# A change to a kernel

A Trainium2 kernel in Tile. Each change is traced through the code before it is run; then its result is given, and at the end why.

## The inputs

From the reference program:

~~~python
D_MODEL = 1024
BATCH = 1
SEQ = 256
DEPTH = 2
N_MIXERS = 2
N_HEADS = 16
HEAD_DIM = 64
ATTN_WIDTH = N_HEADS * HEAD_DIM
NSA_KV_GROUPS = 4
NSA_Q_PER_GROUP = N_HEADS // NSA_KV_GROUPS
CMP_BLOCK = 32
CMP_STRIDE = 16
CMP_HIDDEN = 2 * HEAD_DIM
SLC_BLOCK = 64
SLC_TOPK = 16
WINDOW = 512
FORCE_SCORE = 1.0e4
NSA_IN_COLS = ATTN_WIDTH + 6 * NSA_KV_GROUPS * HEAD_DIM + 3 * N_HEADS
FOX_IN_COLS = 3 * ATTN_WIDTH + N_HEADS
FOX_F_BIAS_INIT = 3.0
Q_BLOCK = 128
ROPE_THETA = 10000.0
PEER_HEADS = 8
PEER_N_KEYS = 128
PEER_N_EXPERTS = PEER_N_KEYS * PEER_N_KEYS
PEER_QUERY_DIM = 256
PEER_TOPK = 16
PEER_TOKEN_CHUNK = 128
RMS_EPS = 1e-6
NEG_INF = -1e30
kernel_name = 'hybrid_nsa_fox_peer'
~~~

The reference program's inputs, by name, type and shape:

~~~text
x: float32 [1, 256, 1024]
l0_attn_norm: float32 [1024]
l0_w_in: float32 [1024, 2608]
l0_cmp_pe_k: float32 [4, 32, 64]
l0_cmp_w1_k: float32 [4, 32, 64, 128]
l0_cmp_w2_k: float32 [4, 128, 64]
l0_cmp_pe_v: float32 [4, 32, 64]
l0_cmp_w1_v: float32 [4, 32, 64, 128]
l0_cmp_w2_v: float32 [4, 128, 64]
l0_w_out: float32 [1024, 1024]
l0_ffn_norm: float32 [1024]
l0_peer_wq: float32 [1024, 2048]
l0_peer_keys: float32 [8, 2, 128, 128]
l0_peer_u: float32 [16384, 1024]
l0_peer_v: float32 [16384, 1024]
l1_attn_norm: float32 [1024]
l1_w_in: float32 [1024, 3088]
l1_f_bias: float32 [16]
l1_w_out: float32 [1024, 1024]
l1_ffn_norm: float32 [1024]
l1_peer_wq: float32 [1024, 2048]
l1_peer_keys: float32 [8, 2, 128, 128]
l1_peer_u: float32 [16384, 1024]
l1_peer_v: float32 [16384, 1024]
final_norm: float32 [1024]
~~~

## The kernel

This version passes the check below. Parts that the changes do not touch are left out, as marked.

~~~python
import numpy as np
from contextlib import ExitStack
import concourse.bass as bass
import concourse.tile as tile
from concourse import mybir
from concourse._compat import with_exitstack
F32 = mybir.dt.float32
F32R = mybir.dt.float32r
F16 = mybir.dt.float16
BF16 = mybir.dt.bfloat16
U32 = mybir.dt.uint32
AF = mybir.ActivationFunctionType
ALU = mybir.AluOpType
AX = mybir.AxisListType
P = 128
S = 256
D = 1024
NB = 128
NEG = -1.0e30
FMIN = -3.0e38
GSC = 32768.0
EPS = 1e-6
RSK = 0.703952253
G0 = 20
NE = 64
LC = 16384
CAND_N = [16, 8, 5, 4, 3, 2, 2, 2]
CAND_START = [0, 16, 24, 29, 33, 36, 38, 40] + list(range(42, 50))
NCAND = 50
NSA_TILES = [(0, 512), (512, 512), (1024, 512), (1536, 512), (2048, 256), (2304, 304)]
FOX_TILES = [(0, 512), (512, 512), (1024, 512), (1536, 512), (2048, 512), (2560, 512)]
@with_exitstack
def body(ctx, tc, A, out):
    nc = tc.nc
    V, ACT, PE, GP, SP = nc.vector, nc.scalar, nc.tensor, nc.gpsimd, nc.sync
    const = ctx.enter_context(tc.tile_pool(name="const", bufs=1))
    arena = const.tile([P, LC], F32, name="arena")
    xh = const.tile([P, 8, S], F32R, name="xh")
    xl = const.tile([P, 8, S], F32R, name="xl")
    ident = const.tile([P, P], F32, name="ident")
    identb = const.tile([P, P], BF16, name="identb")
    maskb = const.tile([P, P], BF16, name="maskb")
    iota = const.tile([P, P, 4], F16, name="iota")
    dram = ctx.enter_context(tc.tile_pool(name="dram", bufs=1, space=bass.MemoryType.DRAM))
    big = ctx.enter_context(tc.tile_pool(name="big", bufs=1))
    ustr = ctx.enter_context(tc.tile_pool(name="ustr", bufs=2))
    vst = ctx.enter_context(tc.tile_pool(name="vst", bufs=2))
    sm = ctx.enter_context(tc.tile_pool(name="sm", bufs=2))
    ps = ctx.enter_context(tc.tile_pool(name="ps", bufs=2, space=bass.MemoryType.PSUM))
    def view(v, shape):
        if len(shape) > 1:
            names = "abcde"[:len(shape)]
            v = v.rearrange("p (" + " ".join(names) + ") -> p " + " ".join(names),
                            **{k: s for k, s in zip(names[1:], shape[1:])})
        return v
    def ar(off, *shape, dt=None):
        v = arena[:, off:off + int(np.prod(shape))]
        return view(v.bitcast(dt) if dt is not None else v, shape)
    cnt = [0]
    def tl(pool, tag, shape, dt=F32, bufs=2):
        cnt[0] += 1
        t = pool.tile([P] + list(shape), dt, tag=tag, bufs=bufs, name=f"{tag}_{cnt[0]}")
        return t
    def pst(tag, bufs=2):
        return tl(ps, tag, [512], bufs=bufs)
    def smt(tag, shape, dt=F32, bufs=2):
        return tl(sm, tag, shape, dt, bufs)
    def t4k(*shape, dt=F32):
        return tl(vst, "vhl", shape, dt, 3)
    def t2k(*shape, dt=F32):
        return tl(vst, "vraw", shape, dt, 3)
    HB = 10240
    h = ar(HB, 2, D)
    h_dram = tl(dram, "hd", [2, D], bufs=1)
    def h_out():
        SP.dma_start(h_dram, h)
    def h_in(src=None):
        SP.dma_start(h, h_dram if src is None else src)
    xsrc = A["x"].rearrange("(t p) d -> p t d", p=P)
    for tt in range(2):
        SP.dma_start(h[:, tt], xsrc[:, tt])
    ACT.dma_start(ident, A["ident"])
    V.tensor_copy(identb, ident)
    GP.iota(iota, pattern=[[1, P], [0, 4]], base=0, channel_multiplier=0, allow_small_or_imprecise_dtypes=True)
    mtmp = t2k(P)
    ACT.dma_start(mtmp, A["cmask"])
    V.tensor_copy(maskb, mtmp)
    def split(raw, hi, lo, eng=None):
        ACT.copy(hi, raw)
        (eng or V).tensor_tensor(lo, raw, hi.bitcast(F32), ALU.subtract)
    def rstd_of(tt, junk):
        ss = smt("ss", [2])
        for nh in range(2):
            ACT.activation(junk[:, nh * 512:nh * 512 + 512], h[:, tt, nh * 512:nh * 512 + 512], AF.Square, accum_out=ss[:, nh:nh + 1])
        w, wk, y0, a, z, e, p = (smt(f"r{i}", [1]) for i in range(7))
        sh = smt("sh", [1], U32)
        V.tensor_scalar(w, ss[:, 0:1], ss[:, 1:2], EPS * D, ALU.add, ALU.add)
        V.tensor_scalar(sh, w.bitcast(U32), 1, None, ALU.logical_shift_right)
        V.tensor_scalar(y0.bitcast(U32), sh, -1.0, float(0x5F1FFFF9), ALU.mult, ALU.add)
        V.tensor_scalar(wk, w, RSK * RSK, None, ALU.mult)
        V.tensor_scalar(a, y0, y0, w, ALU.mult, ALU.mult)
        V.tensor_scalar(z, a, -2.38924456, y0, ALU.add, ALU.mult)
        V.tensor_scalar(e, z, z, wk, ALU.mult, ALU.mult)
        V.tensor_scalar(p, e, 0.375, -1.25, ALU.mult, ALU.add)
        V.tensor_scalar(p, p, e, 1.875, ALU.mult, ALU.add)
        rs = smt("rs", [1])
        V.tensor_scalar(rs, p, z, -RSK * float(D) ** 0.5, ALU.mult, ALU.mult)
        return rs
    def gain_in(gi):
        g = t4k(D)
        SP.dma_start(g, A["gains"][gi:gi + 1, :].broadcast_to((P, D)))
        return g
    def norm_T(tt, gain, y_off):
        y = ar(y_off + tt * D, D)
        rs = rstd_of(tt, y)
        for nh in range(2):
            cs = slice(nh * 512, nh * 512 + 512)
            V.scalar_tensor_tensor(y[:, cs], h[:, tt, cs], rs, gain[:, cs], ALU.mult, ALU.mult)
            pt = pst("h")
            for c in range(4):
                PE.transpose(pt[:, c * P:(c + 1) * P], y[:, (nh * 4 + c) * P:(nh * 4 + c + 1) * P], ident)
            for c in range(0, 4, 2):
                src = pt[:, c * P:(c + 2) * P].rearrange("p (c t) -> p c t", c=2)
                cc = nh * 4 + c
                hi = xh[:, cc:cc + 2, tt * P:(tt + 1) * P]
                ACT.copy(hi, src)
                V.tensor_tensor(xl[:, cc:cc + 2, tt * P:(tt + 1) * P], src, hi.bitcast(F32), ALU.subtract)
    ring = [0]
    def w_half(HL, src, n, eng=None):
        i = ring[0] % 3
        ring[0] += 1
        raw = ar(i * 2048, 4, 512)[:, :, :n]
        hi = view(HL[:, i * 4096:i * 4096 + 2048], (4, 512))[:, :, :n]
        lo = view(HL[:, i * 4096 + 2048:i * 4096 + 4096], (4, 512))[:, :, :n]
        SP.dma_start(raw, src)
        for c in range(0, 4, 2):
            split(raw[:, c:c + 2], hi[:, c:c + 2], lo[:, c:c + 2], eng)
        return hi, lo
    def proj_mm(o, n, half, tt, sh, sl, wh, wl):
        tsl = slice(tt * P, (tt + 1) * P)
        for c in range(4):
            cc = half * 4 + c
            PE.matmul(o[:, :n], sh[:, cc, tsl], wh[:, c], start=cc == 0, stop=False)
            PE.matmul(o[:, :n], sh[:, cc, tsl], wl[:, c], start=False, stop=False)
            PE.matmul(o[:, :n], sl[:, cc, tsl], wh[:, c], start=False, stop=cc == 7)
    def proj_tok(HL, src, n, sh, sl, between=None, first=False):
        o = [pst("m", bufs=4), pst("m", bufs=4)]
        halves = [src[:, half * 4:half * 4 + 4, :] for half in range(2)]
        if first:
            ws = [w_half(HL, x, n, GP) for x in halves]
            for tt in range(2):
                for half in range(2):
                    proj_mm(o[tt], n, half, tt, sh, sl, *ws[half])
            return o
        for half in range(2):
            wh, wl = w_half(HL, halves[half], n)
            for tt in range(2):
                proj_mm(o[tt], n, half, tt, sh, sl, wh, wl)
            if between:
                between()
        return o
    def out_proj(HL, w, oh, ol, gi):
        gain = gain_in(gi)
        o = [[pst("m", bufs=4) for _ in range(2)] for _ in range(2)]
        half_in = lambda i: w_half(HL, w[i // 2][:, i % 2 * 4:i % 2 * 4 + 4, :], 512)
        ws = [half_in(0)]
        for tt in range(2):
            proj_mm(o[tt][0], 512, 0, tt, oh, ol, *ws[0])
        ws += [half_in(i) for i in range(1, 4)]
        for tt in range(2):
            for i in range(1, 4):
                proj_mm(o[tt][i // 2], 512, i % 2, tt, oh, ol, *ws[i])
            for nh in range(2):
                hs = h[:, tt, nh * 512:(nh + 1) * 512]
                V.tensor_tensor(hs, o[tt][nh], hs, ALU.add)
            norm_T(tt, gain, 0)
        h_out()
    def nsa():
        HL = tl(big, "E", [16384], F32R, 1)
        oh = view(HL[:, 12288:14336], (8, S))
        ol = view(HL[:, 14336:16384], (8, S))
        TOK, XO, SO = 10240, 12288, 14336
        qT = ar(6144, 8, S)
        kT = ar(8192, 2, 2, S)
        vt = ar(9216, 2, 2, 256)
        tok = ar(TOK, 2, 2, 4, P)
        X = ar(XO, 2, 16, 4, 16)
        small = ar(SO, 2048)
        gates = small[:, 0:96].rearrange("p (t c) -> p t c", t=2)
        kcT = small[:, 96:128].rearrange("p (g c) -> p g c", g=2)
        vc = small[:, 128:192]
        pe2 = small[:, 192:320].rearrange("p (k g j) -> p k g j", k=2, g=4)
        mc = small[:, 320:384].rearrange("p (k t c) -> p k t c", k=2, t=2)
        w2 = small[:, 384:896].rearrange("p (k g d) -> p k g d", k=2, g=4)
        hidb = small[:, 1024:1536].rearrange("p (k d) -> p k d", k=4)
        tabs = small[:, 1536:2048].rearrange("p (i t e) -> p i t e", i=4, t=2)
        SP.dma_start(tabs, A["rope"])
        SP.dma_start(pe2, A["pe2"])
        SP.dma_start(mc, A["mcmp"])
        SP.dma_start(w2, A["w2"])
        wsrc = {}
        for off, n in NSA_TILES:
            wsrc[off] = A["w_in0"][:, off * 8:(off + n) * 8].rearrange("p (c n) -> p c n", c=8)
        def rope(src, nh, ti, tt, dst, dup=1):
            s3 = src.rearrange("p (h e) -> p h e", e=64)
            ab = t4k(2, 512)
            a = ab[:, 0, :nh * 64].rearrange("p (h e) -> p h e", e=64)
            b = ab[:, 1, :nh * 64].rearrange("p (h e) -> p h e", e=64)
            cs = tabs[:, 2 * ti, tt, :]
            sn = tabs[:, 2 * ti + 1, tt, :]
            V.tensor_tensor(a, s3, cs.unsqueeze(1).broadcast_to((P, nh, 64)), ALU.mult)
            V.tensor_tensor(b[:, :, :32], s3[:, :, 32:], sn[:, :32].unsqueeze(1).broadcast_to((P, nh, 32)), ALU.mult)
            V.tensor_tensor(b[:, :, 32:], s3[:, :, :32], sn[:, 32:].unsqueeze(1).broadcast_to((P, nh, 32)), ALU.mult)
            if dup == 1:
                V.tensor_tensor(dst, a, b, ALU.add)
            else:
                d4 = dst.rearrange("p h (u e) -> p h u e", u=2)
                for u in range(2):
                    V.tensor_tensor(d4[:, :, u], a, b, ALU.add)
        o = proj_tok(HL, wsrc[0], 512, xh, xl, first=True)
        for tt in range(2):
            rope(o[tt][:, :256], 4, 1, tt, tok[:, tt, 0], dup=2)
            t4 = tok[:, tt, 1].rearrange("p g (u e) -> p g u e", u=2)
            for u in range(2):
                ACT.copy(t4[:, :, u], o[tt][:, 256:512].rearrange("p (g e) -> p g e", e=64))
        o = proj_tok(HL, wsrc[512], 512, xh, xl)
        for tt in range(2):
            kf = t2k(4, P)
            rope(o[tt], 8, 1, tt, kf.rearrange("p b (u e) -> p (b u) e", u=2))
            pt = pst("g")
            for b in range(4):
                PE.transpose(pt[:, b * P:(b + 1) * P], kf[:, b], ident)
            ACT.copy(kT.rearrange("p g b t -> p b g t")[:, :, :, tt * P:(tt + 1) * P],
                     pt.rearrange("p (b g t) -> p b g t", b=2, g=2))
        for kv in range(2):
# ... lines 236 to 287 left out
        def q_tile(qi, off):
            o = proj_tok(HL, wsrc[off], 512, xh, xl, step)
            for tt in range(2):
                qf = t2k(4, P)
                rope(o[tt], 8, 0, tt, qf.rearrange("p b (u e) -> p (b u) e", u=2))
                pt = pst("g")
                for b in range(4):
                    PE.transpose(pt[:, b * P:(b + 1) * P], qf[:, b], ident)
                ACT.copy(qT[:, qi * 4:qi * 4 + 4, tt * P:(tt + 1) * P], pt.rearrange("p (b t) -> p b t", b=4))
        q_tile(0, 1024)
        q_tile(1, 1536)
        o = proj_tok(HL, wsrc[2048], 256, xh, xl, step)
        for tt in range(2):
            ACT.copy(vt[:, tt, 0], o[tt][:, :256])
        o = proj_tok(HL, wsrc[2304], 304, xh, xl, step)
        for tt in range(2):
            ACT.copy(vt[:, tt, 1], o[tt][:, :256])
            ACT.activation(gates[:, tt], o[tt][:, 256:304], AF.Sigmoid)
        step()
        pc = ar(XO, 2, 16, 32)
        pcT = ar(XO + 1024, 4, S)
        GP.memset(ar(XO, 1024), 0.0)
        for tt in range(2):
            p3 = pc[:, tt, :, :15]
            for s in range(2):
                sc = pst("h")
                s3 = sc[:, :P].rearrange("p (i c) -> p i c", c=16)
                for j in range(8):
# ... lines 316 to 337 left out
        for j in range(8):
# ... lines 339 to 341 left out
            for qt in range(2):
                K = P * (qt + 1)
# ... lines 344 to 377 left out
            for b in range(2):
                for s in range(2):
                    rows = slice(64 * s, 64 * s + 64)
                    g = g01 + 2 * s
                    gs = slice(64 * g, 64 * g + 64)
                    PE.matmul(po[rows, :S], vt[:, 0, b, gs], PT0[:, s, b, :], start=False, stop=False, tile_position=(0, 64 * s))
                    PE.matmul(po[rows, P:S], vt[:, 1, b, gs], PT1[:, s, b, :], start=False, stop=b == 1, tile_position=(0, 64 * s))
            ACT.copy(oh[:, j], po[:, :S])
            V.tensor_tensor(ol[:, j], po[:, :S], oh[:, j].bitcast(F32), ALU.subtract)
        h_in(xsrc)
        out_proj(HL, A["w_out0"], oh, ol, 1)
    def fox():
        HL = tl(big, "E", [16384], F32R, 1)
        oh = view(HL[:, 12288:14336], (8, S))
        ol = view(HL[:, 14336:16384], (8, S))
        qa = ar(6144, 16, S)
        ka = ar(10240, 16, S)
        vt = ar(14336, 2, D)
        wsrc = [A["w_in1"][:, off * 8:(off + n) * 8].rearrange("p (c n) -> p c n", c=8) for off, n in FOX_TILES]
        for nh in range(2):
            o = proj_tok(HL, wsrc[4 + nh], 512, xh, xl, first=nh == 0)
            for tt in range(2):
                ACT.copy(vt[:, tt, nh * 512:(nh + 1) * 512], o[tt])
        wf = t2k(8, 16)
        wfh = view(HL[:, 12288:12416], (8, 16))
        wfl = view(HL[:, 12416:12544], (8, 16))
        fb = smt("fb", [1], bufs=1)[:16]
        SP.dma_start(wf, A["w_f1"])
        SP.dma_start(fb, A["f_bias"])
        split(wf, wfh, wfl)
        pf = pst("h")
        for c in range(8):
            PE.matmul(pf[:16, :S], wfh[:, c], xh[:, c], start=c == 0, stop=False)
            PE.matmul(pf[:16, :S], wfh[:, c], xl[:, c], start=False, stop=False)
            PE.matmul(pf[:16, :S], wfl[:, c], xh[:, c], start=False, stop=c == 7)
        lf = [t4k(4, S)[:16], t2k(S)[:16]]
        lt = [lf[0][:, i] for i in range(4)] + [lf[1]]
        fx, z, s_, s2, pl = lt
        V.tensor_scalar(fx, pf[:16, :S], fb, None, ALU.add)
        ACT.activation(z, fx, AF.Abs)
        ACT.activation(z, z, AF.Exp, scale=-1.0)
        V.tensor_scalar(s_, z, 2.0, None, ALU.add)
        V.reciprocal(s_, s_)
        V.tensor_tensor(s_, z, s_, ALU.mult)
# ... lines 422 to 437 left out
        for ti in range(4):
            isq = ti < 2
            dst = qa if isq else ka
            o = [pst("m", bufs=4) for _ in range(4)]
            for half in range(2):
                wh, wl = w_half(HL, wsrc[ti][:, half * 4:half * 4 + 4, :], 512)
                for b in range(4):
                    bs = slice(b * P, (b + 1) * P)
                    for c in range(4):
                        cc = half * 4 + c
                        PE.matmul(o[b][:, :S], wh[:, c, bs], xh[:, cc], start=cc == 0, stop=False)
                        PE.matmul(o[b][:, :S], wh[:, c, bs], xl[:, cc], start=False, stop=False)
                        PE.matmul(o[b][:, :S], wl[:, c, bs], xh[:, cc], start=False, stop=cc == 7)
            for b in range(4):
                hd = ((ti % 2) * 4 + b) * 2
                sc = 0.125 if isq else 1.0
                ACT.activation(dst[0:64, hd], o[b][0:64, :S], AF.Copy, scale=sc)
                V.tensor_scalar(dst[0:64, hd + 1], o[b][64:128, :S], sc, None, ALU.mult)
        for j in range(8):
            PTt = t4k(768)
            PT0 = view(PTt[:, :512], (2, S))
            PT1 = view(PTt[:, 512:], (2, P))
            for qt in range(2):
                K = P * (qt + 1)
# ... lines 462 to 483 left out
                if qt:
                    ACT.copy(PT1, pt[:, S:].rearrange("p (s q) -> p s q", s=2))
            po = pst("h")
            for s in range(2):
                rows = slice(64 * s, 64 * s + 64)
                hs = slice(64 * (2 * j + s), 64 * (2 * j + s) + 64)
                PE.matmul(po[rows, :S], vt[:, 0, hs], PT0[:, s, :], start=True, stop=False, tile_position=(0, 64 * s))
                PE.matmul(po[rows, P:S], vt[:, 1, hs], PT1[:, s, :], start=False, stop=True, tile_position=(0, 64 * s))
            ACT.copy(oh[:, j], po[:, :S])
            V.tensor_tensor(ol[:, j], po[:, :S], oh[:, j].bitcast(F32), ALU.subtract)
        h_in()
        out_proj(HL, A["w_out1"], oh, ol, 3)
    def load_split(src, eng=None):
        raw = tl(ustr, "raw", [8, P], bufs=3)
        SP.dma_start(raw, src)
        parts = []
        for hf in range(2):
            hi = tl(ustr, "hi", [4, P], F32R, 4)
            lo = tl(ustr, "lo", [4, P], F32R, 4)
            split(raw[:, 4 * hf:4 * hf + 4], hi, lo, eng)
            parts.append((hi, lo))
        return parts
    def feat_block(parts):
        o = pst("h")
        for c in range(8):
            hi, lo = parts[c // 4]
            PE.matmul(o[:, :S], hi[:, c % 4], xh[:, c], start=c == 0, stop=False)
            PE.matmul(o[:, :S], hi[:, c % 4], xl[:, c], start=False, stop=False)
            PE.matmul(o[:, :S], lo[:, c % 4], xh[:, c], start=False, stop=c == 7)
        return o
    def peer(li):
        wq, keysd, uT, vd = A[f"wq{li}"], A[f"keys{li}"], A[f"u{li}"], A[f"v{li}"]
        T0 = 0
        keys = ar(T0 + 2048, 16, P)
        SP.dma_start(keys, keysd)
        gte = tl(big, "E", [NE, S], F32, 1)
        gtl = ar(0, NB - NE, S)
        off = T0 + 4096
        top = ar(off, 2, 8, 2, 16)
# ... lines 523 to 527 left out
        SB = off
# ... lines 529 to 531 left out
        QT_ = off
        off += 3 * 256
        def scores(b, qT):
            pscore = pst("g")
            for tt in range(2):
                PE.matmul(pscore[:, tt * P:(tt + 1) * P], qT[:, tt * P:(tt + 1) * P], keys[:, b], start=True, stop=True)
            sb = ar(SB + (b % 4) * 256, 2, P)
            ACT.copy(sb, pscore[:, :S].rearrange("p (t k) -> p t k", t=2))
            for tt in range(2):
                s2 = ar(S2 + ((2 * b + tt) % 4) * 128, P)
                V.max(topf[:, tt, b, 0:8], sb[:, tt])
                V.max_index(idx[:, tt, b, 0:8], topf[:, tt, b, 0:8], sb[:, tt])
                V.match_replace(s2, topf[:, tt, b, 0:8], sb[:, tt], FMIN)
                V.max(topf[:, tt, b, 8:16], s2)
                V.max_index(idx[:, tt, b, 8:16], topf[:, tt, b, 8:16], s2)
        last = None
        for b in range(16):
            pq = feat_block(load_split(wq[b], GP))
            if last is not None:
                scores(b - 1, last)
            last = ar(QT_ + (b % 3) * 256, S)
            ACT.copy(last, pq[:, :S])
        scores(15, last)
        st16 = ar(off, 128).bitcast(F16)
        off += 128
        jt16 = ar(off, 128).bitcast(F16)
        off += 128
        SP.dma_start(ar(off, 512), A["jtab"])
        V.tensor_copy(st16, ar(off, 512)[:, :256])
        V.tensor_copy(jt16, ar(off, 512)[:, 256:])
# ... lines 562 to 586 left out
        for tt in range(2):
# ... lines 588 to 632 left out
        def finish(tt):
            pt = pst("g")
            PE.transpose(pt[:, 0:P], i12[:, tt, 0].rearrange("p h k -> p (h k)"), ident)
            PE.transpose(pt[:, P:2 * P], i12[:, tt, 1].rearrange("p h k -> p (h k)"), ident)
            PE.transpose(pt[:, 2 * P:3 * P], gf[:, tt].rearrange("p h k -> p (h k)"), ident)
            ts = slice(tt * P, (tt + 1) * P)
            ACT.copy(hkT[:, 0:3, ts], pt[:, 0:3 * P].rearrange("p (a t) -> p a t", a=3))
            V.tensor_tensor(hkT[:, 3, ts], pt[:, 2 * P:3 * P], hkT[:, 2, ts], ALU.subtract)
        def gate_group(t0, n, lo, hi, tag, bufs, alloc):
            w = hi - lo
            pg = pst(tag, bufs)
# ... lines 644 to 657 left out
        def gates_late(t0):
            pv = gate_group(t0, 8, NE, NB, "m", 4, lambda: t4k(256, 4, dt=F16))
            ACT.activation(gtl[:, :, t0:t0 + 8], pv, AF.Copy, scale=1.0 / GSC)
# ... lines 661 to 667 left out
        acc = [[pst("m", bufs=4) for _ in range(2)] for _ in range(2)]
        def v_gate(g):
            gh = tl(vst, "gh", [S], F32R, 3)
            gl = tl(vst, "gl", [S], F32R, 3)
            split(g, gh, gl)
            return gh, gl
        def v_half(b, nh):
            raw = t2k(512)
            SP.dma_start(raw, vd[b * P:(b + 1) * P, nh * 512:(nh + 1) * 512])
            vhl = t4k(2, 512, dt=F32R)
            split(raw, vhl[:, 0], vhl[:, 1])
            return vhl[:, 0], vhl[:, 1]
        def v_whole(b):
            return load_split(vd[b * P:(b + 1) * P, :].rearrange("p (c n) -> p c n", n=P))
        def v_mm(tt, nh, gg, vv, first=False, last=False):
            ts = slice(tt * P, (tt + 1) * P)
            (gh, gl), (vh, vl) = gg, vv
            PE.matmul(acc[tt][nh], gh[:, ts], vh, start=first, stop=False)
            PE.matmul(acc[tt][nh], gh[:, ts], vl, start=False, stop=False)
            PE.matmul(acc[tt][nh], gl[:, ts], vh, start=False, stop=last)
        for i in range(NB - NE + 1):
# ... lines 689 to 693 left out
            if i > 0:
                gg = v_gate(gtl[:, i - 1])
                for nh in range(2):
                    vv = v_half(NE + i - 1, nh)
                    for tt in range(2):
                        v_mm(tt, nh, gg, vv, first=i == 1)
            if i % 2 == 0 and i < 64:
                t0 = i * 4
                pv = gate_group(t0, 8, 0, NE, "g", 2, lambda: tl(vst, "oh", [256, 4], F16, 2))
                ge = gte[:, :, t0:t0 + 8]
                V.scalar_tensor_tensor(ge, pv, 1.0 / GSC, ge, ALU.mult, ALU.mult)
        h_in()
        gain = gain_in(2) if li == 0 else None
        if li == 1:
            gain = t4k(D)
            SP.dma_start(gain, A["final_norm"].broadcast_to((P, D)))
        for b in range(NE - 3):
            gg = v_gate(gte[:, b])
            vv = v_whole(b)
            for nh in range(2):
                for tt in range(2):
                    v_mm(tt, nh, gg, vv[nh])
        tail = []
        for b in range(NE - 3, NE):
            gg = v_gate(gte[:, b])
            tail.append((gg, v_whole(b) if b > NE - 3 else [v_half(b, nh) for nh in range(2)]))
        for tt in range(2):
            for nh in range(2):
                for i, (gg, vv) in enumerate(tail):
                    v_mm(tt, nh, gg, vv[nh], last=i == 2)
            for nh in range(2):
                hs = h[:, tt, nh * 512:(nh + 1) * 512]
                V.tensor_tensor(hs, acc[tt][nh], hs, ALU.add)
            if li == 0:
                norm_T(tt, gain, 6144)
            else:
                y = ar(6144 + tt * D, D)
                rs = rstd_of(tt, y)
                for nh in range(2):
                    cs = slice(nh * 512, nh * 512 + 512)
                    V.scalar_tensor_tensor(y[:, cs], h[:, tt, cs], rs, gain[:, cs], ALU.mult, ALU.mult)
                    SP.dma_start(out[tt * P:(tt + 1) * P, cs], y[:, cs])
        if li == 0:
            h_out()
    gain0 = gain_in(0)
    for tt in range(2):
        norm_T(tt, gain0, 14336)
    nsa()
    peer(0)
    fox()
    peer(1)
def _half_tiles(w, tiles):
    r = w.reshape(8, P, -1).transpose(1, 0, 2)
    return np.concatenate([r[:, :, o:o + n].reshape(P, 8 * n) for o, n in tiles], axis=1)
def _arrange(inp):
    a = {}
    a["x"] = inp["x"].reshape(S, D)
    a["gains"] = np.stack([inp[k] for k in ("l0_attn_norm", "l0_ffn_norm", "l1_attn_norm", "l1_ffn_norm")])
    a["final_norm"] = inp["final_norm"].reshape(1, D)
    a["ident"] = np.eye(P, dtype=np.float32)
    ii = np.arange(P)
    a["cmask"] = np.where(ii[None, :] <= ii[:, None], 0.0, NEG).astype(np.float32)
    inv = (np.float32(10000.0) ** (-np.arange(32, dtype=np.float32) / np.float32(32))).astype(np.float32)
    ang = (np.arange(S, dtype=np.float32)[:, None] * inv[None, :]).astype(np.float32)
    cs, sn = np.cos(ang).astype(np.float32), np.sin(ang).astype(np.float32)
    cc = np.concatenate([cs, cs], 1)
    sg = np.concatenate([-sn, sn], 1)
    tabs = np.stack([cc * np.float32(0.125), sg * np.float32(0.125), cc, sg])
    a["rope"] = tabs.reshape(4, 2, P, 64).transpose(2, 0, 1, 3)
    hd = np.arange(64)
    kv = lambda i, g: 1024 + (i * 4 + g) * 64 + hd
    pair_heads = [((j // 4 + 2 * s) * 4 + j % 4) for j in range(8) for s in range(2)]
    cols = [kv(0, g) for g in range(4)] + [kv(1, g) for g in range(4)]
    cols += [kv(2, g) for g in (0, 2, 1, 3)] + [kv(4, g) for g in (0, 2, 1, 3)]
    cols += [hh * 64 + hd for hh in pair_heads]
    cols += [kv(3, g) for g in range(4)] + [kv(5, g) for g in range(4)]
    cols += [np.array([1024 + 1536 + b * 16 + g * 4 + r for r in range(4) for g in range(4)]) for b in range(3)]
    cols = np.concatenate(cols)
    a["w_in0"] = _half_tiles(inp["l0_w_in"][:, cols], NSA_TILES)
    rows = np.concatenate([hh * 64 + hd for hh in pair_heads])
    wo = lambda w: w.reshape(8, P, 2, 512).transpose(2, 1, 0, 3)
    a["w_out0"] = wo(inp["l0_w_out"][rows])
    a["w_out1"] = wo(inp["l1_w_out"])
    pk = lambda p: p.reshape(4, 16, 2, 64).transpose(2, 3, 0, 1).reshape(P, 4, 16)
    a["pe2"] = np.stack([pk(inp["l0_cmp_pe_k"]), pk(inp["l0_cmp_pe_v"])], 1)
    w1 = lambda w: w.reshape(4, 16, 2, 64, P).transpose(2, 3, 1, 0, 4).reshape(P, 16, 4, P)
    a["w1"] = np.stack([w1(inp["l0_cmp_w1_k"]), w1(inp["l0_cmp_w1_v"])])
    a["w2"] = np.stack([inp["l0_cmp_w2_k"].transpose(1, 0, 2), inp["l0_cmp_w2_v"].transpose(1, 0, 2)], 1)
    t = np.arange(S).reshape(2, P)
    c = np.arange(16)
    ok = (16 * c[None, None, :] + 31 <= t[:, :, None]).transpose(1, 0, 2)
    a["mcmp"] = np.stack([np.where(ok, 0.0, NEG), ok], 1).astype(np.float32)
    a["w_in1"] = _half_tiles(inp["l1_w_in"][:, :3072], FOX_TILES)
    a["w_f1"] = inp["l1_w_in"][:, 3072:].reshape(8, P, 16).transpose(1, 0, 2)
    a["f_bias"] = inp["l1_f_bias"].reshape(16, 1)
    j = np.repeat(np.arange(16), 16)
    a["jtab"] = np.broadcast_to(np.concatenate([np.array(CAND_START)[j], j]).astype(np.float32), (P, 512))
    for li in range(2):
        p = f"l{li}_peer_"
        a[f"wq{li}"] = inp[p + "wq"].reshape(8, P, 16, P).transpose(2, 1, 0, 3)
        a[f"keys{li}"] = inp[p + "keys"].reshape(16, P, P).transpose(2, 0, 1)
        a[f"u{li}"] = inp[p + "u"].reshape(NB, P, 8, P).transpose(0, 3, 2, 1)
        a[f"v{li}"] = inp[p + "v"]
    return {k: np.ascontiguousarray(np.asarray(x)) for k, x in a.items()}
def kernel(**inputs):
    import concourse.bacc as _bacc
    from concourse.bass_utils import run_bass_kernel_spmd as _run
    arrays = _arrange({k: np.asarray(x) for k, x in inputs.items()})
    nc = _bacc.Bacc("TRN2", target_bir_lowering=False, num_devices=1)
    A = {k: nc.dram_tensor(f"in_{k}", x.shape, mybir.dt.from_np(x.dtype), kind="ExternalInput").ap()
         for k, x in arrays.items()}
    out = nc.dram_tensor("out_0_dram", (S, D), F32, kind="ExternalOutput").ap()
    with tile.TileContext(nc) as tc:
        body(tc, A, out)
    r = _run(nc, [{f"in_{k}": x for k, x in arrays.items()}], core_ids=[0])
    return r.results[0]["out_0_dram"].reshape(1, S, D)
~~~

## The check

Each version is built for the chip and then run in the instruction-level simulator with its race detector on. The run must end, and the outputs must be finite and agree with the reference within bounds. A version can fail by a data race, a semaphore race, a deadlock, NaN or inf, wrong values, a read of memory that it has not written, or a refusal by the build. The simulator fills memory that was never written with NaN and refuses most reads of bytes that still belong to an earlier tile. Tile gives a tile its slot at its first write; tiles of one tag take their slots in the order in which the code first writes them, while other ready work may be reordered; a deadlock over slots is found when the kernel is built.

## Change 1, to the kernel above

~~~diff
--- before.py
+++ after.py
@@ -77,21 +77,23 @@
     def h_in(src=None):
         SP.dma_start(h, h_dram if src is None else src)
     xsrc = A["x"].rearrange("(t p) d -> p t d", p=P)
-    for tt in range(2):
-        SP.dma_start(h[:, tt], xsrc[:, tt])
-    ACT.dma_start(ident, A["ident"])
-    V.tensor_copy(identb, ident)
-    GP.iota(iota, pattern=[[1, P], [0, 4]], base=0, channel_multiplier=0, allow_small_or_imprecise_dtypes=True)
-    mtmp = t2k(P)
-    ACT.dma_start(mtmp, A["cmask"])
-    V.tensor_copy(maskb, mtmp)
+    gcols = const.tile([P, 4, 8], F32, name="gcols")
+    SP.dma_start(ident, A["ident"])
+    for nh in range(2):
+        SP.dma_start(h[:, 0, nh * 512:(nh + 1) * 512], xsrc[:, 0, nh * 512:(nh + 1) * 512])
+    ACT.dma_start(gcols, A["gains"])
+    def late_consts():
+        V.tensor_copy(identb, ident)
+        GP.iota(iota, pattern=[[1, P], [0, 4]], base=0, channel_multiplier=0, allow_small_or_imprecise_dtypes=True)
+        mtmp = t2k(P)
+        SP.dma_start(mtmp, A["cmask"])
+        V.tensor_copy(maskb, mtmp)
     def split(raw, hi, lo, eng=None):
         ACT.copy(hi, raw)
         (eng or V).tensor_tensor(lo, raw, hi.bitcast(F32), ALU.subtract)
-    def rstd_of(tt, junk):
-        ss = smt("ss", [2])
-        for nh in range(2):
-            ACT.activation(junk[:, nh * 512:nh * 512 + 512], h[:, tt, nh * 512:nh * 512 + 512], AF.Square, accum_out=ss[:, nh:nh + 1])
+    def squares(ss, tt, nh, junk):
+        ACT.activation(ar(junk + nh * 512, 512), h[:, tt, nh * 512:nh * 512 + 512], AF.Square, accum_out=ss[:, nh:nh + 1])
+    def rstd_of(ss, tt):
         w, wk, y0, a, z, e, p = (smt(f"r{i}", [1]) for i in range(7))
         sh = smt("sh", [1], U32)
         V.tensor_scalar(w, ss[:, 0:1], ss[:, 1:2], EPS * D, ALU.add, ALU.add)
@@ -103,36 +105,53 @@
         V.tensor_scalar(e, z, z, wk, ALU.mult, ALU.mult)
         V.tensor_scalar(p, e, 0.375, -1.25, ALU.mult, ALU.add)
         V.tensor_scalar(p, p, e, 1.875, ALU.mult, ALU.add)
-        rs = smt("rs", [1])
+        rs = smt(f"rs{tt}", [1])
         V.tensor_scalar(rs, p, z, -RSK * float(D) ** 0.5, ALU.mult, ALU.mult)
         return rs
-    def gain_in(gi):
-        g = t4k(D)
-        SP.dma_start(g, A["gains"][gi:gi + 1, :].broadcast_to((P, D)))
-        return g
-    def norm_T(tt, gain, y_off):
-        y = ar(y_off + tt * D, D)
-        rs = rstd_of(tt, y)
-        for nh in range(2):
-            cs = slice(nh * 512, nh * 512 + 512)
-            V.scalar_tensor_tensor(y[:, cs], h[:, tt, cs], rs, gain[:, cs], ALU.mult, ALU.mult)
-            pt = pst("h")
+    class Norm:
+        def __init__(self, gi, hi, lo, junk):
+            self.gi, self.hi, self.lo, self.junk = gi, hi, lo, junk
+            self.ss, self.rs = [smt("ss", [2]) for _ in range(2)], []
+        def piece(self, tt, nh):
+            pt = pst("g")
             for c in range(4):
-                PE.transpose(pt[:, c * P:(c + 1) * P], y[:, (nh * 4 + c) * P:(nh * 4 + c + 1) * P], ident)
-            for c in range(0, 4, 2):
-                src = pt[:, c * P:(c + 2) * P].rearrange("p (c t) -> p c t", c=2)
                 cc = nh * 4 + c
-                hi = xh[:, cc:cc + 2, tt * P:(tt + 1) * P]
-                ACT.copy(hi, src)
-                V.tensor_tensor(xl[:, cc:cc + 2, tt * P:(tt + 1) * P], src, hi.bitcast(F32), ALU.subtract)
+                o = pt[:, c * P:(c + 1) * P]
+                PE.transpose(o, h[:, tt, cc * P:(cc + 1) * P], ident)
+            for c in range(4):
+                cc = nh * 4 + c
+                o = pt[:, c * P:(c + 1) * P]
+                g = gcols[:, self.gi, cc:cc + 1]
+                hi, lo = (x[:, cc, tt * P:(tt + 1) * P] for x in (self.hi, self.lo))
+                ACT.activation(hi, o, AF.Copy, scale=g)
+                V.scalar_tensor_tensor(lo, o, g, hi.bitcast(F32), ALU.mult, ALU.subtract)
+            squares(self.ss[tt], tt, nh, self.junk)
+            if nh == 1:
+                self.rs.append(rstd_of(self.ss[tt], tt))
+        def scaled(self, hi, lo):
+            for tt in range(2):
+                ts = slice(tt * P, (tt + 1) * P)
+                pt = pst("g")
+                PE.transpose(pt[:, :P], self.rs[tt].broadcast_to((P, P)), ident)
+                row = t2k(P)
+                ACT.copy(row, pt[:, :P])
+                z = t4k(8, P)
+                for q in range(2):
+                    cs = slice(4 * q, 4 * q + 4)
+                    V.tensor_tensor(z[:, cs], self.hi[:, cs, ts].bitcast(F32), self.lo[:, cs, ts].bitcast(F32), ALU.add)
+                    V.tensor_tensor(z[:, cs], z[:, cs], row.unsqueeze(1).broadcast_to((P, 4, P)), ALU.mult)
+                    ACT.copy(hi[:, cs, ts], z[:, cs])
+                    V.tensor_tensor(lo[:, cs, ts], z[:, cs], hi[:, cs, ts].bitcast(F32), ALU.subtract)
     ring = [0]
-    def w_half(HL, src, n, eng=None):
+    def w_half(HL, src, n, eng=None, pieces=1):
         i = ring[0] % 3
         ring[0] += 1
         raw = ar(i * 2048, 4, 512)[:, :, :n]
         hi = view(HL[:, i * 4096:i * 4096 + 2048], (4, 512))[:, :, :n]
         lo = view(HL[:, i * 4096 + 2048:i * 4096 + 4096], (4, 512))[:, :, :n]
-        SP.dma_start(raw, src)
+        for i in range(pieces):
+            cs = slice(i * 4 // pieces, (i + 1) * 4 // pieces)
+            SP.dma_start(raw[:, cs], src[:, cs])
         for c in range(0, 4, 2):
             split(raw[:, c:c + 2], hi[:, c:c + 2], lo[:, c:c + 2], eng)
         return hi, lo
@@ -143,14 +162,16 @@
             PE.matmul(o[:, :n], sh[:, cc, tsl], wh[:, c], start=cc == 0, stop=False)
             PE.matmul(o[:, :n], sh[:, cc, tsl], wl[:, c], start=False, stop=False)
             PE.matmul(o[:, :n], sl[:, cc, tsl], wh[:, c], start=False, stop=cc == 7)
-    def proj_tok(HL, src, n, sh, sl, between=None, first=False):
+    def proj_tok(HL, src, n, sh, sl, between=None, ws=None, steps=()):
         o = [pst("m", bufs=4), pst("m", bufs=4)]
         halves = [src[:, half * 4:half * 4 + 4, :] for half in range(2)]
-        if first:
-            ws = [w_half(HL, x, n, GP) for x in halves]
+        if ws:
+            steps = list(steps)
             for tt in range(2):
                 for half in range(2):
                     proj_mm(o[tt], n, half, tt, sh, sl, *ws[half])
+                    if steps:
+                        steps.pop(0)()
             return o
         for half in range(2):
             wh, wl = w_half(HL, halves[half], n)
@@ -160,21 +181,31 @@
                 between()
         return o
     def out_proj(HL, w, oh, ol, gi):
-        gain = gain_in(gi)
         o = [[pst("m", bufs=4) for _ in range(2)] for _ in range(2)]
         half_in = lambda i: w_half(HL, w[i // 2][:, i % 2 * 4:i % 2 * 4 + 4, :], 512)
         ws = [half_in(0)]
         for tt in range(2):
             proj_mm(o[tt][0], 512, 0, tt, oh, ol, *ws[0])
         ws += [half_in(i) for i in range(1, 4)]
-        for tt in range(2):
-            for i in range(1, 4):
-                proj_mm(o[tt][i // 2], 512, i % 2, tt, oh, ol, *ws[i])
-            for nh in range(2):
-                hs = h[:, tt, nh * 512:(nh + 1) * 512]
-                V.tensor_tensor(hs, o[tt][nh], hs, ALU.add)
-            norm_T(tt, gain, 0)
-        h_out()
+        norm = Norm(gi, oh, ol, 12288)
+        mm = lambda tt, i: proj_mm(o[tt][i // 2], 512, i % 2, tt, oh, ol, *ws[i])
+        def add(tt, nh):
+            for q in range(2):
+                hs = slice(nh * 512 + q * 256, nh * 512 + q * 256 + 256)
+                V.tensor_tensor(h[:, tt, hs], o[tt][nh][:, q * 256:q * 256 + 256], h[:, tt, hs], ALU.add)
+        mm(0, 1)
+        add(0, 0)
+        mm(0, 2)
+        mm(0, 3)
+        add(0, 1)
+        mm(1, 1)
+        add(1, 0)
+        norm.piece(0, 0)
+        mm(1, 2)
+        norm.piece(0, 1)
+        mm(1, 3)
+        add(1, 1)
+        return norm
     def nsa():
         HL = tl(big, "E", [16384], F32R, 1)
         oh = view(HL[:, 12288:14336], (8, S))
@@ -194,10 +225,6 @@
         w2 = small[:, 384:896].rearrange("p (k g d) -> p k g d", k=2, g=4)
         hidb = small[:, 1024:1536].rearrange("p (k d) -> p k d", k=4)
         tabs = small[:, 1536:2048].rearrange("p (i t e) -> p i t e", i=4, t=2)
-        SP.dma_start(tabs, A["rope"])
-        SP.dma_start(pe2, A["pe2"])
-        SP.dma_start(mc, A["mcmp"])
-        SP.dma_start(w2, A["w2"])
         wsrc = {}
         for off, n in NSA_TILES:
             wsrc[off] = A["w_in0"][:, off * 8:(off + n) * 8].rearrange("p (c n) -> p c n", c=8)
@@ -217,12 +244,24 @@
                 d4 = dst.rearrange("p h (u e) -> p h u e", u=2)
                 for u in range(2):
                     V.tensor_tensor(d4[:, :, u], a, b, ALU.add)
-        o = proj_tok(HL, wsrc[0], 512, xh, xl, first=True)
+        norm = Norm(0, xh, xl, 12288)
+        norm.piece(0, 0)
+        norm.piece(0, 1)
+        ws = [w_half(HL, wsrc[0][:, :4], 512, pieces=2)]
+        SP.dma_start(h[:, 1], xsrc[:, 1])
+        ws.append(w_half(HL, wsrc[0][:, 4:], 512, GP))
+        SP.dma_start(tabs, A["rope"])
+        SP.dma_start(pe2, A["pe2"])
+        o = proj_tok(HL, wsrc[0], 512, xh, xl, ws=ws, steps=[lambda: norm.piece(1, 0), lambda: norm.piece(1, 1)])
+        SP.dma_start(mc, A["mcmp"])
+        SP.dma_start(w2, A["w2"])
+        late_consts()
         for tt in range(2):
+            V.tensor_scalar(tabs[:, :, tt], tabs[:, :, tt], norm.rs[tt], None, ALU.mult)
             rope(o[tt][:, :256], 4, 1, tt, tok[:, tt, 0], dup=2)
             t4 = tok[:, tt, 1].rearrange("p g (u e) -> p g u e", u=2)
             for u in range(2):
-                ACT.copy(t4[:, :, u], o[tt][:, 256:512].rearrange("p (g e) -> p g e", e=64))
+                ACT.activation(t4[:, :, u], o[tt][:, 256:512].rearrange("p (g e) -> p g e", e=64), AF.Copy, scale=norm.rs[tt])
         o = proj_tok(HL, wsrc[512], 512, xh, xl)
         for tt in range(2):
             kf = t2k(4, P)
@@ -298,11 +337,11 @@
         q_tile(1, 1536)
         o = proj_tok(HL, wsrc[2048], 256, xh, xl, step)
         for tt in range(2):
-            ACT.copy(vt[:, tt, 0], o[tt][:, :256])
+            ACT.activation(vt[:, tt, 0], o[tt][:, :256], AF.Copy, scale=norm.rs[tt])
         o = proj_tok(HL, wsrc[2304], 304, xh, xl, step)
         for tt in range(2):
-            ACT.copy(vt[:, tt, 1], o[tt][:, :256])
-            ACT.activation(gates[:, tt], o[tt][:, 256:304], AF.Sigmoid)
+            ACT.activation(vt[:, tt, 1], o[tt][:, :256], AF.Copy, scale=norm.rs[tt])
+            ACT.activation(gates[:, tt], o[tt][:, 256:304], AF.Sigmoid, scale=norm.rs[tt])
         step()
         pc = ar(XO, 2, 16, 32)
         pcT = ar(XO + 1024, 4, S)
@@ -385,8 +424,8 @@
             ACT.copy(oh[:, j], po[:, :S])
             V.tensor_tensor(ol[:, j], po[:, :S], oh[:, j].bitcast(F32), ALU.subtract)
         h_in(xsrc)
-        out_proj(HL, A["w_out0"], oh, ol, 1)
-    def fox():
+        return out_proj(HL, A["w_out0"], oh, ol, 1)
+    def fox(norm):
         HL = tl(big, "E", [16384], F32R, 1)
         oh = view(HL[:, 12288:14336], (8, S))
         ol = view(HL[:, 14336:16384], (8, S))
@@ -394,22 +433,27 @@
         ka = ar(10240, 16, S)
         vt = ar(14336, 2, D)
         wsrc = [A["w_in1"][:, off * 8:(off + n) * 8].rearrange("p (c n) -> p c n", c=8) for off, n in FOX_TILES]
+        ws = [w_half(HL, wsrc[4][:, i * 4:i * 4 + 4], 512, GP) for i in range(2)]
         for nh in range(2):
-            o = proj_tok(HL, wsrc[4 + nh], 512, xh, xl, first=nh == 0)
+            steps = [lambda: norm.piece(1, 0), lambda: norm.piece(1, 1)]
+            o = proj_tok(HL, wsrc[4 + nh], 512, xh, xl, ws=None if nh else ws, steps=steps)
+            if nh == 0:
+                norm.scaled(oh, ol)
+                h_out()
             for tt in range(2):
-                ACT.copy(vt[:, tt, nh * 512:(nh + 1) * 512], o[tt])
+                ACT.activation(vt[:, tt, nh * 512:(nh + 1) * 512], o[tt], AF.Copy, scale=norm.rs[tt])
         wf = t2k(8, 16)
-        wfh = view(HL[:, 12288:12416], (8, 16))
-        wfl = view(HL[:, 12416:12544], (8, 16))
+        wfh = tl(vst, "gh", [S], F32R, 3)[:, :128].rearrange("p (c n) -> p c n", c=8)
+        wfl = tl(vst, "gl", [S], F32R, 3)[:, :128].rearrange("p (c n) -> p c n", c=8)
         fb = smt("fb", [1], bufs=1)[:16]
         SP.dma_start(wf, A["w_f1"])
         SP.dma_start(fb, A["f_bias"])
         split(wf, wfh, wfl)
         pf = pst("h")
         for c in range(8):
-            PE.matmul(pf[:16, :S], wfh[:, c], xh[:, c], start=c == 0, stop=False)
-            PE.matmul(pf[:16, :S], wfh[:, c], xl[:, c], start=False, stop=False)
-            PE.matmul(pf[:16, :S], wfl[:, c], xh[:, c], start=False, stop=c == 7)
+            PE.matmul(pf[:16, :S], wfh[:, c], oh[:, c], start=c == 0, stop=False)
+            PE.matmul(pf[:16, :S], wfh[:, c], ol[:, c], start=False, stop=False)
+            PE.matmul(pf[:16, :S], wfl[:, c], oh[:, c], start=False, stop=c == 7)
         lf = [t4k(4, S)[:16], t2k(S)[:16]]
         lt = [lf[0][:, i] for i in range(4)] + [lf[1]]
         fx, z, s_, s2, pl = lt
@@ -445,9 +489,9 @@
                     bs = slice(b * P, (b + 1) * P)
                     for c in range(4):
                         cc = half * 4 + c
-                        PE.matmul(o[b][:, :S], wh[:, c, bs], xh[:, cc], start=cc == 0, stop=False)
-                        PE.matmul(o[b][:, :S], wh[:, c, bs], xl[:, cc], start=False, stop=False)
-                        PE.matmul(o[b][:, :S], wl[:, c, bs], xh[:, cc], start=False, stop=cc == 7)
+                        PE.matmul(o[b][:, :S], wh[:, c, bs], oh[:, cc], start=cc == 0, stop=False)
+                        PE.matmul(o[b][:, :S], wh[:, c, bs], ol[:, cc], start=False, stop=False)
+                        PE.matmul(o[b][:, :S], wl[:, c, bs], oh[:, cc], start=False, stop=cc == 7)
             for b in range(4):
                 hd = ((ti % 2) * 4 + b) * 2
                 sc = 0.125 if isq else 1.0
@@ -492,7 +536,7 @@
             ACT.copy(oh[:, j], po[:, :S])
             V.tensor_tensor(ol[:, j], po[:, :S], oh[:, j].bitcast(F32), ALU.subtract)
         h_in()
-        out_proj(HL, A["w_out1"], oh, ol, 3)
+        return out_proj(HL, A["w_out1"], oh, ol, 3)
     def load_split(src, eng=None):
         raw = tl(ustr, "raw", [8, P], bufs=3)
         SP.dma_start(raw, src)
@@ -503,20 +547,19 @@
             split(raw[:, 4 * hf:4 * hf + 4], hi, lo, eng)
             parts.append((hi, lo))
         return parts
-    def feat_block(parts):
-        o = pst("h")
-        for c in range(8):
+    def feat_block(parts, sh=xh, sl=xl, o=None, cs=range(8)):
+        o = pst("h") if o is None else o
+        for c in cs:
             hi, lo = parts[c // 4]
-            PE.matmul(o[:, :S], hi[:, c % 4], xh[:, c], start=c == 0, stop=False)
-            PE.matmul(o[:, :S], hi[:, c % 4], xl[:, c], start=False, stop=False)
-            PE.matmul(o[:, :S], lo[:, c % 4], xh[:, c], start=False, stop=c == 7)
+            PE.matmul(o[:, :S], hi[:, c % 4], sh[:, c], start=c == 0, stop=False)
+            PE.matmul(o[:, :S], hi[:, c % 4], sl[:, c], start=False, stop=False)
+            PE.matmul(o[:, :S], lo[:, c % 4], sh[:, c], start=False, stop=c == 7)
         return o
-    def peer(li):
+    def peer(li, norm):
         wq, keysd, uT, vd = A[f"wq{li}"], A[f"keys{li}"], A[f"u{li}"], A[f"v{li}"]
         T0 = 0
         keys = ar(T0 + 2048, 16, P)
         SP.dma_start(keys, keysd)
-        gte = tl(big, "E", [NE, S], F32, 1)
         gtl = ar(0, NB - NE, S)
         off = T0 + 4096
         top = ar(off, 2, 8, 2, 16)
@@ -536,22 +579,33 @@
             for tt in range(2):
                 PE.matmul(pscore[:, tt * P:(tt + 1) * P], qT[:, tt * P:(tt + 1) * P], keys[:, b], start=True, stop=True)
             sb = ar(SB + (b % 4) * 256, 2, P)
-            ACT.copy(sb, pscore[:, :S].rearrange("p (t k) -> p t k", t=2))
             for tt in range(2):
+                ACT.activation(sb[:, tt], pscore[:, tt * P:(tt + 1) * P], AF.Copy, scale=norm.rs[tt])
                 s2 = ar(S2 + ((2 * b + tt) % 4) * 128, P)
                 V.max(topf[:, tt, b, 0:8], sb[:, tt])
                 V.max_index(idx[:, tt, b, 0:8], topf[:, tt, b, 0:8], sb[:, tt])
                 V.match_replace(s2, topf[:, tt, b, 0:8], sb[:, tt], FMIN)
                 V.max(topf[:, tt, b, 8:16], s2)
                 V.max_index(idx[:, tt, b, 8:16], topf[:, tt, b, 8:16], s2)
+        sh, sl = norm.hi, norm.lo
+        parts = [load_split(wq[b], GP) for b in range(2)]
+        lead = [feat_block(parts[b], sh, sl, None, range(4)) for b in range(2)]
+        norm.piece(1, 1)
         last = None
         for b in range(16):
-            pq = feat_block(load_split(wq[b], GP))
+            if b < 2:
+                pq = feat_block(parts[b], sh, sl, lead[b], range(4, 8))
+            else:
+                pq = feat_block(load_split(wq[b], GP), sh, sl)
+            if b == 2:
+                norm.scaled(xh, xl)
+                h_out()
             if last is not None:
                 scores(b - 1, last)
             last = ar(QT_ + (b % 3) * 256, S)
             ACT.copy(last, pq[:, :S])
         scores(15, last)
+        gte = tl(big, "E", [NE, S], F32, 1)
         st16 = ar(off, 128).bitcast(F16)
         off += 128
         jt16 = ar(off, 128).bitcast(F16)
@@ -703,7 +757,6 @@
                 ge = gte[:, :, t0:t0 + 8]
                 V.scalar_tensor_tensor(ge, pv, 1.0 / GSC, ge, ALU.mult, ALU.mult)
         h_in()
-        gain = gain_in(2) if li == 0 else None
         if li == 1:
             gain = t4k(D)
             SP.dma_start(gain, A["final_norm"].broadcast_to((P, D)))
@@ -717,38 +770,44 @@
         for b in range(NE - 3, NE):
             gg = v_gate(gte[:, b])
             tail.append((gg, v_whole(b) if b > NE - 3 else [v_half(b, nh) for nh in range(2)]))
+        def fin(tt, nh):
+            for i, (gg, vv) in enumerate(tail):
+                v_mm(tt, nh, gg, vv[nh], last=i == 2)
+            for q in range(2):
+                hs = slice(nh * 512 + q * 256, nh * 512 + q * 256 + 256)
+                V.tensor_tensor(h[:, tt, hs], acc[tt][nh][:, q * 256:q * 256 + 256], h[:, tt, hs], ALU.add)
+        if li == 0:
+            nxt = Norm(2, xh, xl, 6144)
+            fin(0, 0)
+            fin(0, 1)
+            fin(1, 0)
+            nxt.piece(0, 0)
+            fin(1, 1)
+            nxt.piece(0, 1)
+            return nxt
         for tt in range(2):
+            ss = smt("ss", [2])
+            y = ar(8192 + tt * D, D)
             for nh in range(2):
-                for i, (gg, vv) in enumerate(tail):
-                    v_mm(tt, nh, gg, vv[nh], last=i == 2)
+                fin(tt, nh)
+                squares(ss, tt, nh, 6144)
+                cs = slice(nh * 512, nh * 512 + 512)
+                V.tensor_tensor(y[:, cs], h[:, tt, cs], gain[:, cs], ALU.mult)
+            rs = rstd_of(ss, tt)
+            ACT.activation(y[:, :512], y[:, :512], AF.Copy, scale=rs)
+            V.tensor_scalar(y[:, 512:], y[:, 512:], rs, None, ALU.mult)
             for nh in range(2):
-                hs = h[:, tt, nh * 512:(nh + 1) * 512]
-                V.tensor_tensor(hs, acc[tt][nh], hs, ALU.add)
-            if li == 0:
-                norm_T(tt, gain, 6144)
-            else:
-                y = ar(6144 + tt * D, D)
-                rs = rstd_of(tt, y)
-                for nh in range(2):
-                    cs = slice(nh * 512, nh * 512 + 512)
-                    V.scalar_tensor_tensor(y[:, cs], h[:, tt, cs], rs, gain[:, cs], ALU.mult, ALU.mult)
-                    SP.dma_start(out[tt * P:(tt + 1) * P, cs], y[:, cs])
-        if li == 0:
-            h_out()
-    gain0 = gain_in(0)
-    for tt in range(2):
-        norm_T(tt, gain0, 14336)
-    nsa()
-    peer(0)
-    fox()
-    peer(1)
+                cs = slice(nh * 512, nh * 512 + 512)
+                (ACT, SP)[nh].dma_start(out[tt * P:(tt + 1) * P, cs], y[:, cs])
+    norm = peer(0, nsa())
+    peer(1, fox(norm))
 def _half_tiles(w, tiles):
     r = w.reshape(8, P, -1).transpose(1, 0, 2)
     return np.concatenate([r[:, :, o:o + n].reshape(P, 8 * n) for o, n in tiles], axis=1)
 def _arrange(inp):
     a = {}
     a["x"] = inp["x"].reshape(S, D)
-    a["gains"] = np.stack([inp[k] for k in ("l0_attn_norm", "l0_ffn_norm", "l1_attn_norm", "l1_ffn_norm")])
+    a["gains"] = np.stack([inp[k].reshape(8, P).T for k in ("l0_attn_norm", "l0_ffn_norm", "l1_attn_norm", "l1_ffn_norm")], 1)
     a["final_norm"] = inp["final_norm"].reshape(1, D)
     a["ident"] = np.eye(P, dtype=np.float32)
     ii = np.arange(P)
~~~

### Trace

1. The hunks in the diff's order.
- Setup: adds `gcols` [P,4,8] in `const`, loads only h tile 0 (h is `ar(10240)`), and moves the mask and iota work into `late_consts`.
- `rstd_of`, `squares`: the sums move to a passed `ss`; tags `rs0`, `rs1` replace `rs`.
- `Norm` replaces `norm_T`: tags `ss`, `g`, `vraw`, `vhl`; arena junk at 12288 or 6144.
- `w_half` gains `pieces`; `proj_tok` gains `ws` and `steps`.
- `out_proj`: norm pieces are interleaved with the matmuls, `norm.hi/lo` are `oh/ol`, and a norm is returned.
- `nsa`: a new opening; `tabs`, V and gates are scaled by `norm.rs`.
- `fox`: takes a norm, calls `scaled(oh, ol)`, and moves `wfh/wfl` to tags `gh`, `gl`.
- `feat_block`, `peer`: a split accumulation `lead`, a later `gte`, a new tail with `fin`.
- `_arrange`: `gains` becomes [P,4,8].

2. Are the gain indices right? `inp[k].reshape(8, P).T` is [P,8], and stacking four on axis 1 gives [P,4,8]. `gcols[:, gi, cc:cc+1]` is then the gain of feature cc*128+p, which is the partition after `PE.transpose(o, h[:, tt, cc * P:(cc + 1) * P], ident)`. That matches.

3. Is each operand of `piece` legal? PE writes F32 PSUM from SBUF. `ACT.activation(hi, o, AF.Copy, scale=g)` reads PSUM with a [P,1] scale. `V.scalar_tensor_tensor(lo, o, g, hi...)` has one PSUM tensor and one SBUF tensor, and the PSUM page of the Trainium skill limits VectorE to one PSUM tensor input. Legal.

4. Does `for i in range(pieces)` in `w_half` spoil the ring index? `raw`, `hi` and `lo` are built before the loop rebinds `i`, and nothing later uses it. For pieces=2 the slices are 0:2 and 2:4. Closed.

5. Norm 0 in `nsa`, by hand. Pieces (0,0) and (0,1) run at the start. Then h[:,1] is loaded. `proj_tok` with `ws` does tt=0 half=0, pops piece(1,0); tt=0 half=1, pops piece(1,1); then tt=1 twice. So xh for tokens 128..255 is written before tt=1 reads it. `ss[1]` gets column 0 from `squares(…,1,0)` and column 1 from `squares(…,1,1)`, then `rstd_of` reads both. `norm.rs` holds two entries before the `tabs` scaling.

6. `tok` begins at 10240 and covers h. It is first written by rope after pieces (1,0) and (1,1) have read h[:,1]; Tile records the write-after-read. The junk at 12288..13312 lies in X, whose first real use is later. `small` starts at 14336. No clash.

7. Is rs applied once everywhere in `nsa`? `tabs[:, :, tt]` is multiplied in place once, before any rope call that reads it, so compressed K, kT and q are scaled through rope. The V paths and the Sigmoid take `scale=norm.rs[tt]`. Consistent.

8. `out_proj` in `nsa`: `norm = Norm(gi, oh, ol, 12288)` makes two fresh `ss` tiles. Does piece(0,0) overwrite oh too soon? It writes oh[:, 0:4, 0:128]. The readers of tokens 0..127 are mm(0,0) (the early half), mm(0,1), mm(0,2) and mm(0,3), all earlier in program order. mm(1,2) and mm(1,3) read tokens 128..255 only. Closed.

9. Which pieces does that norm receive? In `out_proj`: `norm.piece(0, 0)`, `norm.piece(0, 1)`, then `mm(1, 3)`, `add(1, 1)`, `return norm`. In `peer`: after `lead`, `norm.piece(1, 1)`. Four are needed: (0,0), (0,1), (1,0), (1,1). Is (1,0) called anywhere between? `peer(0, nsa())` passes the norm straight in. `peer` starts with `keys`, offsets and `scores`; the left-out parts there are lines the diff leaves unchanged, which know no `norm` argument or `piece`. No call of piece(1,0) exists for it.

10. The consequence in data: `lead = [feat_block(parts[b], sh, sl, None, range(4)) ...]` reads sh[:, 0:4] over all 256 tokens. For tokens 128..255 those bytes of `oh` are still the attention output of feature blocks 0..3, not h times gain. They were written under HL, so this read is finite and owned, but the values are wrong.

11. The consequence in `ss`: piece(1,1) does `squares(self.ss[1], 1, 1, junk)`, writing `ss[:, 1:2]`, and because `nh == 1` then `rstd_of(self.ss[1], 1)`. Its first use is `V.tensor_scalar(w, ss[:, 0:1], ss[:, 1:2], ...)`. Column 0 of this tile has no writer at all, since only `squares` with nh=0 fills it.

12. What lies in that column? Tag `ss` has bufs=2. Norm 0 took two slots at its two first writes; norm 1's `ss[0]` takes one again at piece(0,0), and `ss[1]` takes the other at piece(1,1). The four bytes per partition of column 0 were last written for norm 0's tile and never for this one. The check says that most such reads are refused. No schedule changes this, as no instruction that could write the column exists.

13. Could an earlier failure come first? `lead` uses both `h` slots; `piece(1,1)` uses tag `g`, so no slot wait closes a cycle: lead[0] is finished at b=0 and copied before b=2 asks for `h`. Two open groups sit in separate banks, so their `start` flags do not disturb each other.

14. Is `E` deadlocked? `gte` is now created after `scores(15, last)`, after the last `feat_block` on `oh`, so HL can be released before the first write of `gte`. Closed.

15. The other norm, for `fox`: in `peer(0)` `fin(0,0)`, `fin(0,1)`, `fin(1,0)`, piece(0,0), `fin(1,1)`, piece(0,1), with (1,0) and (1,1) in the steps of `fox`. All four are present; for nh=1 `ws=None`, so the steps are not run twice. The norm returned by `fox`'s own `out_proj` again lacks (1,0).

16. The tail of `peer(1)`: `ss` gets both columns from `squares` for nh 0 and 1 before `rstd_of`; y at 8192..10240 lies below h, and the junk at 6144 is separate. Fine.

17. Weighing: the missing `piece(1, 0)` gives two faults. The stale `oh` values would only show in the outputs at the end. The read of the unwritten column of `ss[1]` occurs in `peer(0)` during the run and is stopped there, on every schedule. The forecast is a refused read of bytes never written for that tile, with wrong values as the second possibility.

Verdict before the run: it reads memory that it has not written, or goes out of bounds (chance of passing: 2 in 100).

### Result

The version read memory that it had not written, or went out of bounds.

~~~text
RuntimeError: Attempt to read data for sbuf tensor ss_209_1610 (id: 111) accessed memory that's potentially conflicting with
  - ss_4_90 (line 62, id: 16)
~~~

## Trying a fix

Steps 9, 11 and 12 found this fault. `ss_209` is the `ss[1]` whose column 0 has no writer, and `ss_4` is norm 0's `ss[1]`, the slot's earlier owner. `out_proj` must supply `norm.piece(1, 0)`; placing it there serves both layers.

~~~diff
--- before.py
+++ after.py
@@ -205,4 +205,5 @@
         norm.piece(0, 1)
         mm(1, 3)
+        norm.piece(1, 0)
         add(1, 1)
         return norm
~~~

The new piece fills column 0 of `ss[1]` and blocks 0 to 3 of `oh` and `ol` for tokens 128 to 255 before `lead` reads them. `add(1, 0)` and every token-tile-1 matmul on those blocks come earlier. It takes one more `g` slot in turn and closes no cycle. The remaining risk is a later fault that the stopped run hid, such as an arena overlap in left-out lines; that weighs little. Chance of passing: 89 in 100.

The patched version passed the check.

The run confirms that the missing call was the fault and that the stopped run hid no later one that the check can find, in the left-out lines either; the patched version was not run on a chip. The patch cures the fault and gives up nothing of the change, since the interleaving and the later `norm.piece(1, 1)` stay. The call could also stand in `peer` just before `lead`, where it would serve both layers too (by the code; not run).

## Why change 1 failed

The deciding rule, that most reads of bytes still owned by an earlier tile are refused, comes from the check. Before the change, `rstd_of` filled both columns itself in its loop over `nh`, and `norm_T` ran both halves in one call.

A chip would be harmed: by the code, it would sum a stale value into the norm of tokens 128 to 255 and, for feature blocks 0 to 3 of those tokens, multiply `wq` with attention output (not run).

The trace in hindsight. Steps 9, 11 and 12 decided it, and the result settles that the stale column is met first. The patched version does not have the second fault of step 10, stale `oh` in `lead`, since the added call writes those blocks. Step 15's remark that `fox`'s returned norm lacks the piece is cured by the same line, because both layers share `out_proj`. Step 9 touches left-out parts of `peer`, but rests on the diff leaving them unchanged, so they cannot call the new `piece`.

To carry over. When a helper is split into per-part calls spread over several functions, list every (tt, nh) call for each object and check that each column and block has a writer before the reduction or matmul that reads it.
